# A change to a kernel

A Trainium2 kernel in Tile. Each change is traced through the code before it is run; then its result is given, and at the end why.

## The inputs

From the reference program:

~~~python
D_MODEL = 2048
BATCH = 1
SEQ = 256
DEPTH = 1
SB_HEADS = 8
SB_HEAD_DIM = 128
SB_WIDTH = SB_HEADS * SB_HEAD_DIM
SB_BLOCK = 128
SSD_D_INNER = 2048
SSD_HEAD_DIM = 64
SSD_HEADS = SSD_D_INNER // SSD_HEAD_DIM
SSD_GROUPS = 8
SSD_HEADS_PER_GROUP = SSD_HEADS // SSD_GROUPS
SSD_STATE = 128
SSD_CONV = 4
SSD_CHUNK = 256
SSD_CONV_CH = SSD_D_INNER + 2 * SSD_GROUPS * SSD_STATE
MEM_LEN = 256
MEM_HEADS = 4
MEM_HEAD_DIM = 256
MEM_WIDTH = MEM_HEADS * MEM_HEAD_DIM
N_BRANCHES = 3
NORM_EPS = 1e-6
IN_SPLITS = (SB_WIDTH, SB_WIDTH, SB_WIDTH, SB_WIDTH,
             SSD_D_INNER, SSD_CONV_CH, SSD_HEADS,
             MEM_WIDTH, MEM_WIDTH,
             N_BRANCHES * D_MODEL)
IN_WIDTH = sum(IN_SPLITS)
kernel_name = 'hybrid_stickbreak_ssd_memory_gated'
_drawn_inputs = setup_inputs
def setup_inputs(seed: int = 0) -> dict:
    key = jax.random.key(seed)
    ks = jax.random.split(key, 20)
    def dense(k, fan_in, fan_out):
        return jax.random.normal(k, (DEPTH, fan_in, fan_out), jnp.float32) * fan_in ** -0.5
    def gain(k, dim):
        return 1.0 + 0.02 * jax.random.normal(k, (DEPTH, dim), jnp.float32)
    dt0 = jnp.exp(jax.random.uniform(ks[8], (DEPTH, SSD_HEADS), jnp.float32,
                                     float(np.log(1e-3)), float(np.log(1e-1))))
    dt_bias = dt0 + jnp.log(-jnp.expm1(-dt0))
    a_log = jnp.log(jax.random.uniform(ks[9], (DEPTH, SSD_HEADS), jnp.float32, 1.0, 16.0))
    return {
        'x': jax.random.normal(ks[0], (BATCH, SEQ, D_MODEL), jnp.float32),
        'mem': jax.random.normal(ks[1], (BATCH, MEM_LEN, D_MODEL), jnp.float32),
        'norm_w': gain(ks[2], D_MODEL),
        'mem_norm_w': gain(ks[3], D_MODEL),
        'w_in': dense(ks[4], D_MODEL, IN_WIDTH),
        'b_gate': 0.01 * jax.random.normal(ks[5], (DEPTH, N_BRANCHES * D_MODEL), jnp.float32),
        'conv_w': jax.random.normal(ks[6], (DEPTH, SSD_CONV, SSD_CONV_CH), jnp.float32) * SSD_CONV ** -0.5,
        'conv_b': 0.01 * jax.random.normal(ks[7], (DEPTH, SSD_CONV_CH), jnp.float32),
        'dt_bias': dt_bias,
        'a_log': a_log,
        'd_skip': 1.0 + 0.1 * jax.random.normal(ks[10], (DEPTH, SSD_HEADS), jnp.float32),
        'ssd_norm_w': gain(ks[11], SSD_D_INNER),
        'w_mem_kv': dense(ks[12], D_MODEL, 2 * MEM_WIDTH),
        'w_branch_sb': dense(ks[13], SB_WIDTH, D_MODEL),
        'w_branch_ssd': dense(ks[14], SSD_D_INNER, D_MODEL),
        'w_branch_mem': dense(ks[15], MEM_WIDTH, D_MODEL),
        'w_out': dense(ks[16], D_MODEL, D_MODEL),
        'final_norm_w': 1.0 + 0.02 * jax.random.normal(ks[17], (D_MODEL,), jnp.float32),
    }
def setup_inputs(seed=0):
    import zlib
    import numpy as np
    out = dict(_drawn_inputs(seed))
    spreads = {}
    factors = {'norm_w': 3.555,
     'mem_norm_w': 8.0,
     'b_gate': 26.698,
     'conv_b': 58.076,
     'ssd_norm_w': 48.512,
     'final_norm_w': 8.01,
     'd_skip': 8.0}
    for name, (base, spread) in spreads.items():
        noise = np.random.default_rng([zlib.crc32(name.encode()), seed]).standard_normal(out[name].shape)
        drawn = base * np.exp(spread * noise) if base else spread * noise
        out[name] = __import__('jax').numpy.asarray(drawn.astype(out[name].dtype))
    for name, factor in factors.items():
        out[name] = (out[name] * factor).astype(out[name].dtype)
    return out
~~~

## The kernel

This version passes the check below.

~~~python
import heapq
from collections import deque
from contextlib import ExitStack
import concourse.bass as bass
import concourse.tile as tile
from concourse import mybir
from concourse.masks import make_identity
from concourse._compat import with_exitstack
F32 = mybir.dt.float32
F32R = mybir.dt.float32r
AF = mybir.ActivationFunctionType
ALU = mybir.AluOpType
AX = mybir.AxisListType
P = 128
D = 2048
T = 256
NKT = D // P
GW = 512
KC = 2
KCC = 4
EPS = 1e-6
RAWB = 4
LATE = 3
WARM = 8
LATE_C = 2
NEG = -1.0e30
SB_HEADS = 8
MEM_HEADS = 4
SSD_GROUPS = 8
SSD_HEADS = 32
C_SBQ, C_SBK, C_SBV, C_SBZ = 0, 1024, 2048, 3072
C_SSDZ, C_XBC, C_DT = 4096, 6144, 10240
C_MEMQ, C_MEMZ, C_GATE = 10272, 11296, 12320
@with_exitstack
def trunk_kernel(
    ctx: ExitStack,
    tc: tile.TileContext,
    x, mem, x_cols, mem_cols, w_cols, w_in, b_gate, dt_bias, a_log,
    d_skip, w_mem_kv, w_branch_sb, w_branch_ssd, w_branch_mem,
    w_out, final_norm_w, out,
):
    nc = tc.nc
    const = ctx.enter_context(tc.tile_pool(name="const", bufs=1))
    big = ctx.enter_context(tc.tile_pool(name="big", bufs=16))
    stage = ctx.enter_context(tc.tile_pool(name="stage", bufs=3))
    tmp = ctx.enter_context(tc.tile_pool(name="tmp", bufs=2))
    sm = ctx.enter_context(tc.tile_pool(name="sm", bufs=4))
    dram = ctx.enter_context(tc.tile_pool(name="dram", bufs=1, space=bass.MemoryType.DRAM))
    psA = ctx.enter_context(tc.tile_pool(name="psA", bufs=2, space=bass.MemoryType.PSUM))
    psB = ctx.enter_context(tc.tile_pool(name="psB", bufs=4, space=bass.MemoryType.PSUM))
    cnt = [0]
    def nm(s):
        cnt[0] += 1
        return f"{s}_{cnt[0]}"
    def slot(shape, dt=F32, n="slot"):
        return big.tile(shape, dt, tag="slot", name=nm(n))
    def t4(shape, n="t4"):
        return tmp.tile(shape, F32, tag="t4", name=nm(n), bufs=2)
    def ta(shape, n):
        return tmp.tile(shape, F32, tag="ta", name=nm(n), bufs=4)
    def tb(shape, n, dt=F32):
        return tmp.tile(shape, dt, tag="tb", name=nm(n), bufs=4)
    def tq(shape, n):
        return tmp.tile(shape, F32, tag="tq", name=nm(n), bufs=2)
    def small(shape, n="small"):
        return sm.tile(shape, F32, tag="small", name=nm(n), bufs=12)
    def small2(shape, n):
        return tmp.tile(shape, F32, tag="cu", name=nm(n), bufs=2)
    def bank(shape, n="bank"):
        return psB.tile(shape, F32, tag="bank", name=nm(n))
    ctx.enter_context(tc.manual_schedule())
    wcols = const.tile([P, 192], F32, name="wcols")
    normw, ssdw, convb = wcols[:, 0:16], wcols[:, 16:32], wcols[:, 32:64]
    convw = wcols[:, 64:192].rearrange("p (j i) -> p j i", i=32)
    ones = const.tile([P, P], F32, name="ones")
    nc.gpsimd.memset(ones, 1.0)
    ident = const.tile([P, P], F32, name="ident")
    make_identity(nc, ident)
    mhalf = const.tile([P, 2], F32, name="mhalf")
    nc.gpsimd.memset(mhalf, -0.5)
    warm = bank([P, P], "warm")
    def keep_warm(n):
        for _ in range(n):
            nc.tensor.matmul(warm, ones, ones, start=True, stop=True)
    keep_warm(WARM)
    tri = const.tile([P, P], F32, name="tri")
    nc.gpsimd.affine_select(out=tri, in_=ones, compare_op=ALU.is_ge, fill=0.0,
                            base=0, pattern=[[1, P]], channel_multiplier=-1)
    smask = const.tile([P, P], F32, name="smask")
    past = const.tile([P, P], F32, name="past")
    nc.gpsimd.memset(past, 0.0)
    nc.gpsimd.affine_select(out=smask, in_=past, compare_op=ALU.is_gt, fill=NEG, base=0,
                            pattern=[[1, P]], channel_multiplier=-1)
    nc.gpsimd.affine_select(out=past, in_=ones, compare_op=ALU.is_ge, fill=0.0, base=0,
                            pattern=[[1, P]], channel_multiplier=-1)
    drow = const.tile([P, SSD_HEADS], F32, name="drow")
    rs_mem = const.tile([P, 2], F32, name="rs_mem")
    rs_x = const.tile([P, 2], F32, name="rs_x")
    rbc_m = const.tile([P, T], F32, name="rbc_m")
    rbc_x = const.tile([P, T], F32, name="rbc_x")
    dts = const.tile([P, 2, SSD_HEADS], F32, name="dts")
    nac = const.tile([P, 2, SSD_HEADS], F32, name="nac")
    edge = const.tile([P, 2, SSD_HEADS], F32, name="edge")
    def rsqrt_mean(dst, ss, n, k):
        m = small([P, k], "ms")
        nc.gpsimd.tensor_scalar(m, ss, 1.0 / n, EPS, ALU.mult, ALU.add)
        nc.gpsimd.tensor_tensor(dst, m, mhalf[:, 0:k], ALU.pow)
    def split(*parts):
        for hi, _, src, scale in parts:
            nc.scalar.activation(hi, src, AF.Copy, **({} if scale is None else {"scale": scale}))
        for hi, lo, src, scale in parts:
            h32 = hi.bitcast(F32)
            if scale is None:
                nc.vector.tensor_tensor(lo, src, h32, ALU.subtract)
            else:
                nc.vector.scalar_tensor_tensor(lo, src, scale, h32, ALU.mult, ALU.subtract)
    class Cols:
        def __init__(self, nk, n):
            self.hl = [slot([P, 4, 2, T], F32R, n) for _ in range(nk // 4)]
        def at(self, kt, n=None):
            s = self.hl[kt // 4]
            k = kt % 4 if n is None else slice(kt % 4, kt % 4 + n)
            return s[:, k, 0], s[:, k, 1]
        def both(self, kt):
            return self.hl[kt // 4][:, kt % 4]
    lanes = [deque(), deque()]
    late = []
    now = [0]
    def defer(fn, chunks=LATE):
        cnt[0] += 1
        heapq.heappush(late, (now[0] + chunks, cnt[0], fn))
    def advance(lane):
        while lane:
            try:
                next(lane[0])
                return
            except StopIteration:
                lane.popleft()
    def pump():
        now[0] += 1
        while late and late[0][0] <= now[0]:
            heapq.heappop(late)[2]()
        advance(lanes[now[0] % 2])
    def finish():
        while lanes[0] or lanes[1]:
            for lane in lanes:
                advance(lane)
    def drain():
        while lanes[0] or lanes[1] or late:
            pump()
    def silu(a, chunks=LATE):
        defer(lambda: nc.scalar.activation(a, a, AF.Silu), chunks)
    def load_chunk(w, c0, width, k0, kc):
        raw = stage.tile([P, kc, width], F32, tag="raw", name=nm("raw"), bufs=RAWB)
        nc.sync.dma_start(
            raw, w[k0 * P:(k0 + kc) * P, c0:c0 + width].rearrange("(k p) n -> p k n", p=P))
        return raw
    def gemm_cols(lhs, nk, w, c0, evac):
        acc = psA.tile([P, 2, 2, T], F32, tag="acc", name=nm("acc"), bufs=2)
        for k0 in range(0, nk, KCC):
            raw = load_chunk(w, c0, 2 * P, k0, KCC)
            wh = stage.tile([P, KCC, 2 * P], F32R, tag="wh", name=nm("wh"))
            wl = stage.tile([P, KCC, 2 * P], F32R, tag="wl", name=nm("wl"))
            split((wh, wl, raw, None))
            for kt in range(k0, k0 + KCC):
                first, last = kt == 0, kt == nk - 1
                for b in range(2):
                    nc.tensor.matmul(acc[:, b], wh[:, kt - k0, b * P:(b + 1) * P],
                                     lhs.both(kt), start=first, stop=False,
                                     skip_group_check=True)
                for b in range(2):
                    nc.tensor.matmul(acc[:, b, 1], wl[:, kt - k0, b * P:(b + 1) * P],
                                     lhs.at(kt)[0], start=False, stop=last,
                                     skip_group_check=True)
            pump()
        defer(lambda: evac(acc), LATE_C)
    def fold(dst, acc):
        nc.scalar.activation(dst, acc[:, :, 1], AF.Copy)
        nc.vector.tensor_tensor(dst, acc[:, :, 0], dst, ALU.add)
    def gemm(lhs, nk, w, c0, evac, along=None, sizes=None):
        acc2 = psA.tile([P, 2, GW], F32, tag="acc", name=nm("acc"), bufs=2)
        acc = [acc2[:, 0], acc2[:, 1]]
        k0 = 0
        for kc in sizes or [KC] * (nk // KC):
            raw = load_chunk(w, c0, GW, k0, kc)
            wh = stage.tile([P, kc, GW], F32R, tag="wh", name=nm("wh"))
            wl = stage.tile([P, kc, GW], F32R, tag="wl", name=nm("wl"))
            split((wh, wl, raw, None))
            if along is not None:
                along(k0)
            for j in range(kc):
                kt = k0 + j
                lh, ll = lhs.at(kt)
                first, last = kt == 0, kt == nk - 1
                for t in range(2):
                    a = acc[t]
                    tt = slice(t * P, (t + 1) * P)
                    nc.tensor.matmul(a, lh[:, tt], wh[:, j], start=first, stop=False)
                    nc.tensor.matmul(a, lh[:, tt], wl[:, j], start=False, stop=False)
                    nc.tensor.matmul(a, ll[:, tt], wh[:, j], start=False, stop=last)
            k0 += kc
            pump()
        defer(lambda: evac(acc))
    def to_cols(dst, b0):
        def evac(acc):
            fold(dst[:, b0:b0 + 2], acc)
        return evac
    def to_split_cols(dst, b0, scale=None):
        def evac(acc):
            u = tmp.tile([P, 2, T], F32, tag="cu", name=nm("u"), bufs=2)
            fold(u, acc)
            if scale is not None:
                nc.vector.tensor_tensor(u, u, scale.unsqueeze(1).to_broadcast([P, 2, T]),
                                        ALU.mult)
            defer(lambda: split((*dst.at(b0, 2), u, None)), 1)
        return evac
    def to_split_rows(hi, lo, c0, scales):
        def evac(acc):
            split(*[(hi[:, t, c0:c0 + GW], lo[:, t, c0:c0 + GW], acc[t], scales[:, t:t + 1])
                    for t in range(2)])
        return evac
    def to_rows(dst, c0):
        def evac(acc):
            for t in range(2):
                nc.scalar.activation(dst[:, t, c0:c0 + GW], acc[t], AF.Copy)
        return evac
    def load_cols(src, n):
        raw = [slot([P, 8, T], F32, n) for _ in range(2)]
        def part(k0, k1):
            nc.sync.dma_start(raw[k0 // 8][:, k0 % 8:(k1 - 1) % 8 + 1],
                              src[:, k0 * T:k1 * T].rearrange("p (k t) -> p k t", t=T))
        return raw, part
    def split_cols(raw, dst, w, k0):
        split(*[(*dst.at(k), raw[k // 8][:, k % 8], w[:, k:k + 1]) for k in (k0, k0 + 1)])
    def load_rows(src, q):
        r = t4([P, 2, GW], "rows")
        nc.scalar.dma_start(
            r, src[:, q * GW:(q + 1) * GW].rearrange("(t p) n -> p t n", p=P))
        return r
    def squares(r, ss, q):
        for t in range(2):
            nc.scalar.activation(r[:, t], r[:, t], AF.Square, accum_out=ss[:, t, q:q + 1])
    def scale_steps(rs, rbc, ss):
        ms = small([P, 2], "ms")
        nc.vector.tensor_reduce(ms, ss, AX.X, ALU.add)
        nc.vector.tensor_scalar(ms, ms, 1.0 / D, EPS, ALU.mult, ALU.add)
        nc.gpsimd.tensor_tensor(rs, ms, mhalf, ALU.pow)
        yield
        dg = tq([P, 2, P], "dg")
        for t in range(2):
            nc.vector.tensor_scalar(dg[:, t], ident, rs[:, t:t + 1], None, ALU.mult)
        yield
        pb = bank([P, T], "rbc")
        nc.tensor.matmul(pb, ones, dg.rearrange("p t k -> p (t k)"), start=True, stop=True)
        yield
        nc.vector.tensor_copy(rbc, pb)
        yield
    memT = Cols(NKT, "memT")
    hT = Cols(NKT, "hT")
    mraw, mload = load_cols(mem_cols[:, NKT:], "mraw")
    xraw, xload = load_cols(x_cols, "xraw")
    ss_m = const.tile([P, 2, 4], F32, name="ss_m")
    ss_x = const.tile([P, 2, 4], F32, name="ss_x")
    kT = Cols(8, "kT")
    vh = slot([P, 2, 1024], F32R, "vh")
    vl = slot([P, 2, 1024], F32R, "vl")
    def along0(k0):
        if k0 == 0:
            split((*memT.at(0), mem0, memw[:, 0:1]))
            mload(1, 2)
        elif k0 < 4:
            split((*memT.at(k0), mraw[0][:, k0], memw[:, k0:k0 + 1]))
            mload(k0 + 1, k0 + (3 if k0 == 3 else 2))
        else:
            split_cols(mraw, memT, memw, k0)
            if k0 < 14:
                mload(k0 + 2, k0 + 4)
        if k0 == 6:
            nc.sync.dma_start(wcols, w_cols)
            nc.sync.dma_start(drow, d_skip.partition_broadcast(P))
        if k0 >= 8:
            q = k0 // 2 - 4
            r = load_rows(mem, q)
            defer(lambda: squares(r, ss_m, q), 2)
    def along1(k0):
        if k0 < 8:
            q = k0 // 2
            r = load_rows(x, q)
            defer(lambda: squares(r, ss_x, q), 2)
            if q == 3:
                defer(lambda: scale_x(scale_steps(rs_x, rbc_x, ss_x)), 3)
        xload(k0, k0 + 2)
    x_ready = []
    def scale_x(steps):
        for _ in steps:
            defer(lambda: scale_x(steps), 1)
            return
        for k in range(0, NKT, 2):
            defer(lambda k=k: scale_pair(k), 3 * k // 4)
    def scale_pair(k):
        part = xraw[k // 8][:, k % 8:k % 8 + 2]
        nc.vector.tensor_tensor(part, part, rbc_x.unsqueeze(1).to_broadcast([P, 2, T]),
                                ALU.mult)
        split_cols(xraw, hT, normw, k)
        x_ready.append(k)
    head = tb([P, NKT + T], "head")
    memw, mem0 = head[:, 0:NKT], head[:, NKT:]
    nc.scalar.dma_start(head, mem_cols[:, 0:NKT + T])
    nc.scalar.preload_act_table_set("silu_and_others")
    def later(acc):
        lanes[0].append(scale_steps(rs_mem, rbc_m, ss_m))
        defer(lambda: to_split_rows(vh, vl, 0, rs_mem)(acc), 4)
    gemm(memT, NKT, w_mem_kv, 1024, later, along=along0,
         sizes=[1] * 4 + [2] * 6)
    gemm(memT, NKT, w_mem_kv, 1024 + GW, to_split_rows(vh, vl, GW, rs_mem), along=along1)
    for g in range(4):
        gemm_cols(memT, NKT, w_mem_kv, 2 * g * P, to_split_cols(kT, 2 * g, rbc_m))
    finish()
    assert len(x_ready) == NKT // 2
    acT = dram.tile([SSD_HEADS, T], F32, name="acT")
    def dt_steps():
        w = t4([P, 10, 2, SSD_HEADS], "dtw")
        xv, ab, den, r, z, po, adt = (w[:, i] for i in range(7))
        av, dtb, arow, fold = w[:, 7, 0], w[:, 8, 0], w[:, 8, 1], w[0:64, 9, 0]
        nc.scalar.dma_start(dtb, dt_bias.partition_broadcast(P))
        nc.scalar.dma_start(arow, a_log.partition_broadcast(P))
        nc.gpsimd.tensor_tensor(fold, ident[0:64, 0:32], ident[0:64, 32:64], ALU.add)
        acc = bank([64, T], "dtp")
        for kt in range(NKT):
            for i, part in enumerate(hT.at(kt)):
                nc.tensor.matmul(acc, wd2[:, kt].rearrange("p a b -> p (a b)"), part,
                                 start=(kt + i == 0), stop=(kt == NKT - 1 and i == 1))
            if kt % 4 == 3:
                yield
        dT = tq([64, T], "dT")
        nc.vector.tensor_copy(dT, acc)
        yield
        acc = bank([P, 2, SSD_HEADS], "dtr")
        for t in range(2):
            nc.tensor.matmul(acc[:, t], dT[:, t * P:(t + 1) * P], fold, start=True, stop=True)
        yield
        nc.vector.tensor_tensor(xv, acc, dtb.unsqueeze(1).to_broadcast([P, 2, SSD_HEADS]),
                                ALU.add)
        nc.scalar.activation(ab, xv, AF.Abs)
        nc.scalar.activation(ab, ab, AF.Exp, scale=-1.0)
        nc.scalar.activation(av, arow, AF.Exp)
        yield
        nc.vector.tensor_scalar(den, ab, 2.0, None, ALU.add)
        nc.vector.reciprocal(r, den)
        nc.vector.tensor_tensor(r, r, ab, ALU.mult)
        nc.vector.tensor_tensor(z, r, r, ALU.mult)
        nc.vector.tensor_scalar(po, z, 2.0 / 19.0, 2.0 / 17.0, ALU.mult, ALU.add)
        for k in range(15, 0, -2):
            nc.vector.tensor_tensor(po, po, z, ALU.mult)
            nc.vector.tensor_scalar(po, po, 2.0 / k, None, ALU.add)
            if k % 4 == 3:
                yield
        nc.vector.tensor_tensor(po, po, r, ALU.mult)
        nc.vector.scalar_tensor_tensor(dts.rearrange("p a b -> p (a b)"),
                                       xv.rearrange("p a b -> p (a b)"), 0.0,
                                       po.rearrange("p a b -> p (a b)"), ALU.max, ALU.add)
        nc.vector.tensor_tensor(adt, dts, av.unsqueeze(1).to_broadcast([P, 2, SSD_HEADS]),
                                ALU.mult)
        yield
        ps = bank([P, 3, SSD_HEADS], "acps")
        nc.tensor.matmul(ps[:, 0], tri, adt[:, 0], start=True, stop=True)
        nc.tensor.matmul(ps[:, 1], tri, adt[:, 1], start=True, stop=True)
        nc.tensor.matmul(ps[:, 2], ones, adt[:, 0], start=True, stop=True)
        yield
        nc.vector.tensor_copy(nac, ps[:, 0:2])
        nc.vector.tensor_tensor(edge[:, 0], nac[:, 0], ps[:, 2], ALU.subtract)
        nc.vector.tensor_scalar(edge[:, 1], nac[:, 1], -1.0, None, ALU.mult)
        nc.scalar.activation(edge, edge, AF.Exp)
        yield
        pt = bank([SSD_HEADS, T], "act")
        for t in range(2):
            nc.tensor.transpose(pt[:, t * P:(t + 1) * P], nac[:, t], ident)
        yield
        at = tq([SSD_HEADS, T], "at")
        nc.vector.tensor_scalar(at, pt, -1.0, None, ALU.mult)
        nc.scalar.dma_start(acT, at)
        yield
    wdt = tb([P, NKT, SSD_HEADS], "wdt")
    nc.sync.dma_start(wdt, w_in[:, C_DT:C_DT + SSD_HEADS].rearrange("(k p) n -> p k n", p=P))
    wd2 = tmp.tile([P, NKT, 2, SSD_HEADS], F32R, tag="t4", name=nm("wd2"), bufs=2)
    def start_dt():
        split((wd2[:, :, 0], wd2[:, :, 1], wdt, None))
        lanes[0].append(dt_steps())
    defer(start_dt, 4)
    qM = Cols(8, "qM")
    zM = slot([P, 8, T], F32, "zM")
    zS = slot([P, 8, T], F32, "zS")
    for g in range(4):
        gemm_cols(hT, NKT, w_in, C_MEMQ + 2 * g * P, to_split_cols(qM, 2 * g))
    for dst, c0 in ((zM, C_MEMZ), (zS, C_SBZ)):
        for g in range(4):
            gemm_cols(hT, NKT, w_in, c0 + 2 * g * P, to_cols(dst, 2 * g))
    oM = Cols(8, "oM")
    def mem_head(h):
        lg = bank([P, 2, T], "mlg")
        for t in range(2):
            for d in range(2):
                qh, ql = (a[:, t * P:(t + 1) * P] for a in qM.at(2 * h + d))
                kh, kl = kT.at(2 * h + d)
                nc.tensor.matmul(lg[:, t], qh, kh, start=(d == 0), stop=False)
                nc.tensor.matmul(lg[:, t], qh, kl, start=False, stop=False)
                nc.tensor.matmul(lg[:, t], ql, kh, start=False, stop=(d == 1))
        yield
        mx = small([P, 2], "mx")
        nc.vector.tensor_reduce(mx, lg, AX.X, ALU.max)
        nmx = small([P, 2], "nmx")
        nc.vector.tensor_scalar(nmx, mx, -1.0 / 16.0, None, ALU.mult)
        pr = ta([P, 2, T], "mpr")
        sums = small([P, 2], "sums")
        for t in range(2):
            nc.scalar.activation(pr[:, t], lg[:, t], AF.Exp, bias=nmx[:, t:t + 1],
                                 scale=1.0 / 16.0, accum_out=sums[:, t:t + 1])
        rec = small([P, 2], "rec")
        nc.vector.reciprocal(rec, sums)
        for t in range(2):
            nc.vector.tensor_scalar(pr[:, t], pr[:, t], rec[:, t:t + 1], None, ALU.mult)
        yield
        pp = bank([P, 2, T], "mpp")
        for m in range(2):
            for t in range(2):
                nc.tensor.transpose(pp[:, m, t * P:(t + 1) * P], pr[:, t, m * P:(m + 1) * P],
                                    ident)
        yield
        ph = tb([P, 2, T], "mph", F32R)
        pl = tb([P, 2, T], "mpl", F32R)
        split((ph, pl, pp, None))
        yield
        po = bank([P, 2, T], "mpo")
        for d in range(2):
            for m in range(2):
                cs = slice(h * T + d * P, h * T + (d + 1) * P)
                nc.tensor.matmul(po[:, d], vh[:, m, cs], ph[:, m], start=(m == 0), stop=False)
                nc.tensor.matmul(po[:, d], vh[:, m, cs], pl[:, m], start=False, stop=False)
                nc.tensor.matmul(po[:, d], vl[:, m, cs], ph[:, m], start=False, stop=(m == 1))
        yield
        o = tq([P, 2, T], "mo")
        nc.vector.tensor_tensor(o, po, zM[:, 2 * h:2 * h + 2], ALU.mult)
        split((*oM.at(2 * h, 2), o, None))
        yield
    def start_mem():
        nc.scalar.preload_act_table_set("natural_log_exp_and_others")
        for h in range(MEM_HEADS):
            lanes[1 - h % 2].append(mem_head(h))
    for i, z in enumerate((zM, zS)):
        for q in range(2):
            silu(z[:, 4 * q:4 * q + 4], LATE + 2 * i + q)
    defer(start_mem, LATE + 4)
    qS = slot([P, 8, T], F32, "qS")
    kS = slot([P, 8, T], F32, "kS")
    vS = slot([P, 2, 1024], F32, "vS")
    for dst, c0 in ((qS, C_SBQ), (kS, C_SBK)):
        for g in range(4):
            gemm_cols(hT, NKT, w_in, c0 + 2 * g * P, to_cols(dst, 2 * g))
    for g in range(2):
        gemm(hT, NKT, w_in, C_SBV + g * GW, to_rows(vS, g * GW))
    oS = Cols(8, "oS")
    ra = const.tile([P, P], F32R, name="ra")
    rb = const.tile([P, P], F32R, name="rb")
    def sb_head(h):
        hs = slice(h * P, (h + 1) * P)
        lg = bank([P, 3, P], "slg")
        nc.tensor.matmul(lg[:, 0:3:2], kS[:, h, 0:P], qS[:, h], start=True, stop=True)
        nc.tensor.matmul(lg[:, 1], kS[:, h, P:T], qS[:, h, P:T], start=True, stop=True)
        yield
        lm = ta([P, 3, P], "lm")
        nc.vector.scalar_tensor_tensor(lm[:, 0:2], lg[:, 0:2], 128.0 ** -0.5,
                                       smask.unsqueeze(1).to_broadcast([P, 2, P]),
                                       ALU.mult, ALU.add)
        nc.vector.tensor_scalar(lm[:, 2], lg[:, 2], 128.0 ** -0.5, None, ALU.mult)
        yield
        sp = t4([P, 3, P], "sp")
        nc.scalar.activation(sp, lm, AF.Abs)
        nc.scalar.activation(sp, sp, AF.Exp, scale=-1.0)
        nc.scalar.activation(sp, sp, AF.Ln, bias=ones[:, 0:1])
        yield
        nc.vector.scalar_tensor_tensor(sp, lm, 0.0, sp, ALU.max, ALU.add)
        nc.gpsimd.tensor_tensor(lm, lm, sp, ALU.subtract)
        yield
        sph = tb([P, 3, P], "sph", F32R)
        spl = tb([P, 3, P], "spl", F32R)
        split((sph, spl, sp, None))
        yield
        cu = bank([P, 4, P], "scu")
        for i, a in enumerate((sph, spl)):
            nc.tensor.matmul(cu[:, 0:3], ra, a, start=(i == 0), stop=False,
                             skip_group_check=True)
            nc.tensor.matmul(cu[:, 2:4], rb, a[:, 1:3], start=False, stop=(i == 1),
                             skip_group_check=True)
        yield
        nc.vector.tensor_tensor(lm, lm, cu[:, 0:3], ALU.subtract)
        yield
        nc.scalar.activation(lm, lm, AF.Exp)
        yield
        po = bank([P, T], "spo")
        nc.tensor.matmul(po, vS[:, 0, hs], lm[:, 0:3:2], start=True, stop=False,
                         skip_group_check=True)
        nc.tensor.matmul(po[:, P:T], vS[:, 1, hs], lm[:, 1], start=False, stop=True,
                         skip_group_check=True)
        yield
        o = tq([P, T], "so")
        nc.vector.tensor_tensor(o, po, zS[:, h], ALU.mult)
        split((*oS.at(h), o, None))
        yield
    def start_sb():
        nc.gpsimd.tensor_tensor(tri, ones, tri, ALU.subtract)
        nc.scalar.activation(ra, tri, AF.Copy)
        nc.scalar.activation(rb, ones, AF.Copy)
        for h in range(SB_HEADS):
            lanes[h % 2].append(sb_head(h))
    defer(start_sb)
    zD = [slot([P, D], F32, "zD") for _ in range(2)]
    def z_evac(c0):
        def evac(acc):
            for t in range(2):
                nc.scalar.activation(zD[t][:, c0:c0 + GW], acc[t], AF.Copy)
        return evac
    for g in range(4):
        gemm(hT, NKT, w_in, C_SSDZ + g * GW, z_evac(g * GW))
    cT = [slot([P, 8, T], F32, "cT") for _ in range(4)]
    def conv_evac(i0):
        def evac(acc):
            u = tmp.tile([P, 2, T], F32, tag="cu", name=nm("cu"), bufs=2)
            fold(u, acc)
            for b in range(2):
                defer(lambda b=b: taps(u[:, b], i0 + b), 1 + 2 * b)
        def taps(u, i):
            a = cT[i // 8][:, i % 8]
            nc.vector.tensor_scalar(a, u, convw[:, 3, i:i + 1], convb[:, i:i + 1], ALU.mult,
                                    ALU.add)
            for s in range(1, 4):
                nc.vector.scalar_tensor_tensor(a[:, s:T], u[:, 0:T - s],
                                               convw[:, 3 - s, i:i + 1], a[:, s:T],
                                               ALU.mult, ALU.add)
        return evac
    waiting = [zD[i // 2][:, (i % 2) * 1024:(i % 2 + 1) * 1024] for i in range(4)]
    for i, g in enumerate((4, 5, 6, 7, 0, 1, 2, 3)):
        for j in range(2):
            gemm_cols(hT, NKT, w_in, C_XBC + g * GW + 2 * j * P, conv_evac(4 * g + 2 * j))
        waiting.append(cT[g // 2][:, 4 * (g % 2):4 * (g % 2) + 4])
        if i >= 4:
            for j in range(3):
                silu(waiting.pop(0), 10 if not waiting else 1 + j)
    oD = []
    ssd_done = []
    def ssd_group(g):
        heads = slice(4 * g, 4 * g + 4)
        cs = slice(g * T, (g + 1) * T)
        xp = bank([P, 2, T], "xp")
        for b in range(2):
            i = 2 * g + b
            for t in range(2):
                nc.tensor.transpose(xp[:, t, b * P:(b + 1) * P],
                                    cT[i // 8][:, i % 8, t * P:(t + 1) * P], ident)
        dec = []
        for h0 in (4 * g, 4 * g + 2):
            d = ta([P, 2, 2, P], "dec")
            nc.scalar.dma_start(d.rearrange("p h q t -> p h (q t)"),
                                acT[h0:h0 + 2].partition_broadcast(P))
            dec.append(d)
        yield
        xn = tb([P, 2, T], "xn")
        nc.scalar.activation(xn, xp, AF.Copy)
        xs = tb([P, 2, T], "xs")
        xe = tq([P, 3, P], "xe")
        by_head = lambda a: a.rearrange("p (h c) -> p h c", c=64)
        wide = lambda a: a[:, heads].unsqueeze(2).to_broadcast([P, 4, 64])
        xoff = xe[:, 0:2].rearrange("p a b -> p (a b)")
        for t in range(2):
            nc.gpsimd.tensor_tensor(by_head(xs[:, t]), by_head(xn[:, t]), wide(dts[:, t]),
                                    ALU.mult)
            nc.gpsimd.tensor_tensor(by_head(xn[:, t]), by_head(xn[:, t]), wide(drow), ALU.mult)
        nc.gpsimd.tensor_tensor(by_head(xoff), by_head(xs[:, 0]), wide(edge[:, 0]), ALU.mult)
        cb = bank([P, 4, P], "cb")
        bT, cTT = cT[2], cT[3]
        nc.tensor.matmul(cb[:, 0:2], bT[:, g, 0:P], cTT[:, g], start=True, stop=True)
        nc.tensor.matmul(cb[:, 2], bT[:, g, P:T], cTT[:, g, P:T], start=True, stop=True)
        yield
        for i, d in enumerate(dec):
            for e in range(2):
                for q in range(2):
                    h = 4 * g + 2 * i + e
                    nc.vector.tensor_scalar(d[:, e, q], d[:, e, q], nac[:, q, h:h + 1], 0.0,
                                            ALU.add, ALU.min)
        yield
        for d in dec:
            nc.scalar.activation(d, d, AF.Exp)
        yield
        nc.scalar.activation(xe[:, 2], cb[:, 1], AF.Copy)
        cbm = small2([P, 2, P], "cbm")
        nc.vector.tensor_tensor(cbm, cb[:, 0:3:2], past.unsqueeze(1).to_broadcast([P, 2, P]),
                                ALU.mult)
        for d in dec:
            nc.vector.tensor_tensor(d, d, cbm.unsqueeze(1).to_broadcast([P, 2, 2, P]),
                                    ALU.mult)
        yield
        y = bank([P, 2, T], "y")
        for e in range(4):
            xc = slice(e * 64, (e + 1) * 64)
            for q in range(2):
                nc.tensor.matmul(y[:, q, xc], dec[e // 2][:, e % 2, q], xs[:, q, xc], start=True, stop=True)
        off = bank([P, T], "off")
        nc.tensor.matmul(off, xe[:, 2], xoff, start=True, stop=True)
        yield
        nc.vector.tensor_tensor(by_head(xoff), by_head(off), wide(edge[:, 1]), ALU.mult)
        nc.vector.tensor_tensor(xn[:, 1], xn[:, 1], xoff, ALU.add)
        nc.vector.tensor_tensor(xn, y, xn, ALU.add)
        ss = small([P, 2], "gss")
        for t in range(2):
            nc.vector.tensor_tensor(xn[:, t], xn[:, t], zD[t][:, cs], ALU.mult)
        yield
        for t in range(2):
            nc.scalar.activation(xs[:, t], xn[:, t], AF.Square, accum_out=ss[:, t:t + 1])
        rs = small([P, 2], "grs")
        rsqrt_mean(rs, ss, T, 2)
        yield
        for t in range(2):
            nc.scalar.activation(zD[t][:, cs], xn[:, t], AF.Copy, scale=rs[:, t:t + 1])
        ssd_done.append(g)
        yield
    def ssd_cols(g):
        while len(ssd_done) < SSD_GROUPS:
            yield
        if not oD:
            oD.append(Cols(NKT, "oD"))
        ot = bank([P, 2, T], "dot")
        for b in range(2):
            c = (2 * g + b) * P
            for t in range(2):
                nc.tensor.transpose(ot[:, b, t * P:(t + 1) * P], zD[t][:, c:c + P], ident)
        yield
        split(*[(*oD[0].at(2 * g + b), ot[:, b], ssdw[:, 2 * g + b:2 * g + b + 1])
                for b in range(2)])
        yield
    def start_ssd():
        for i in range(SSD_GROUPS):
            lanes[i % 2].append(ssd_group(i))
        for i in range(SSD_GROUPS):
            lanes[i % 2].append(ssd_cols(i))
    defer(start_ssd, 8)
    merged = [slot([P, D], F32, "merged") for _ in range(2)]
    mT = []
    def merged_cols(k0):
        ps = bank([P, 2, T], "mt")
        for j in range(2):
            for t in range(2):
                nc.tensor.transpose(ps[:, j, t * P:(t + 1) * P],
                                    merged[t][:, (k0 + j) * P:(k0 + j + 1) * P], ident)
        defer(lambda: split((*mT[0].at(k0, 2), ps, None)), 2)
    def gate_evac(c0, sig):
        nc.scalar.dma_start(sig[:, 0], b_gate[c0:c0 + GW].partition_broadcast(P))
        def evac(acc):
            for t in (1, 0):
                nc.vector.tensor_tensor(sig[:, t], acc[t], sig[:, 0], ALU.add)
            defer(lambda: nc.scalar.activation(sig, sig, AF.Sigmoid), 1)
        return evac
    def branch_evac(br, g, sig):
        cs = slice(g * GW, (g + 1) * GW)
        def evac(acc):
            for t in range(2):
                if br == 0:
                    nc.vector.tensor_tensor(merged[t][:, cs], acc[t], sig[:, t], ALU.mult)
                else:
                    nc.vector.tensor_tensor(sig[:, t], acc[t], sig[:, t], ALU.mult)
                    nc.gpsimd.tensor_tensor(merged[t][:, cs], merged[t][:, cs], sig[:, t],
                                            ALU.add)
            if br == 2:
                for pr in range(2):
                    defer(lambda pr=pr: merged_cols(4 * g + 2 * pr), 1)
        return evac
    branches = ((4096, oM, 8, w_branch_mem), (0, oS, 8, w_branch_sb), (2048, None, 16, w_branch_ssd))
    for br, (g0, src, nk, wb) in enumerate(branches):
        if br == 2:
            finish()
            mT.append(Cols(NKT, "mT"))
            src = oD[0]
        for g in range(4):
            sig = t4([P, 2, GW], "sig")
            gemm(hT, NKT, w_in, C_GATE + g0 + g * GW, gate_evac(g0 + g * GW, sig))
            gemm(src, nk, wb, g * GW, branch_evac(br, g, sig))
    yo = [slot([P, D], F32, "yo") for _ in range(2)]
    fw = slot([P, D], F32, "fw")
    nc.scalar.dma_start(fw, final_norm_w.partition_broadcast(P))
    ssy = const.tile([P, 2, 5], F32, name="ssy")
    msy = const.tile([P, 2], F32, name="msy")
    def out_half(t, g, acc, xr):
        cs = slice(g * GW, (g + 1) * GW)
        nc.vector.tensor_tensor(yo[t][:, cs], acc, xr, ALU.add)
        junk = tq([P, GW], "junk")
        nc.scalar.activation(junk, yo[t][:, cs], AF.Square, accum_out=ssy[:, t, g:g + 1])
        nc.gpsimd.tensor_tensor(yo[t][:, cs], yo[t][:, cs], fw[:, cs], ALU.mult)
        if g == 2:
            s1 = small([P, 1], "fs")
            nc.vector.tensor_reduce(s1, ssy[:, t, 0:3], AX.X, ALU.add)
            nc.vector.tensor_scalar(msy[:, t:t + 1], s1, 1.0 / D, EPS, ALU.mult, ALU.add)
    def last_cols(t, cs, acc, xr):
        for c in range(cs.start, cs.stop, T):
            yc = yo[t][:, 3 * GW + c:3 * GW + c + T]
            nc.vector.tensor_tensor(yc, acc[:, c - cs.start:c - cs.start + T], xr[:, c:c + T],
                                    ALU.add)
            junk = tq([P, T], "junk")
            q = ssy[:, t, 3 + c // T:4 + c // T]
            nc.scalar.activation(junk, yc, AF.Square, accum_out=q)
            nc.gpsimd.tensor_scalar(msy[:, t:t + 1], q, 1.0 / D, msy[:, t:t + 1], ALU.mult,
                                    ALU.add)
            nc.vector.tensor_tensor(yc, yc, fw[:, 3 * GW + c:3 * GW + c + T], ALU.mult)
    def write_out(t):
        rs = small([P, 1], "frs")
        nc.gpsimd.tensor_tensor(rs, msy[:, t:t + 1], mhalf[:, 0:1], ALU.pow)
        for c0, c1, eng, dma in ((0, 512, nc.vector, nc.sync), (512, 896, nc.scalar, nc.scalar),
                                 (896, 1408, nc.vector, nc.sync),
                                 (1408, 1664, nc.scalar, nc.scalar),
                                 (1664, 2048, nc.vector, nc.sync)):
            o = yo[t][:, c0:c1]
            if eng is nc.vector:
                eng.tensor_scalar(o, o, rs, None, ALU.mult)
            else:
                eng.activation(o, o, AF.Copy, scale=rs)
            dma.dma_start(out[t * P:(t + 1) * P, c0:c1], o)
    def x_chunk(g):
        xr = t4([P, 2, GW], "xr")
        nc.scalar.dma_start(
            xr, x[:, g * GW:(g + 1) * GW].rearrange("(t p) n -> p t n", p=P))
        return xr
    def out_evac(g):
        xr = x_chunk(g)
        def evac(acc):
            for t in range(2):
                out_half(t, g, acc[t], xr[:, t])
        return evac
    for g in range(3):
        gemm(mT[0], NKT, w_out, g * GW, out_evac(g))
    g = 3
    xr = x_chunk(g)
    his, los = [], []
    for k0 in range(0, NKT, KC):
        if k0 % 4 == 0:
            his.append(slot([P, 4, GW], F32R, "wlh"))
            los.append(slot([P, 4, GW], F32R, "wll"))
        raw = load_chunk(w_out, g * GW, GW, k0, KC)
        split((his[-1][:, k0 % 4:k0 % 4 + KC], los[-1][:, k0 % 4:k0 % 4 + KC], raw, None))
    drain()
    for t in range(2):
        tt = slice(t * P, (t + 1) * P)
        for cs in (slice(0, GW),) if t == 0 else (slice(0, T), slice(T, GW)):
            acc = psA.tile([P, 2, GW], F32, tag="acc", name=nm("acc"),
                           bufs=2)[:, 0, 0:cs.stop - cs.start]
            for kt in range(NKT):
                lh, ll = mT[0].at(kt)
                wh, wl = his[kt // 4][:, kt % 4, cs], los[kt // 4][:, kt % 4, cs]
                nc.tensor.matmul(acc, lh[:, tt], wh, start=(kt == 0), stop=False)
                nc.tensor.matmul(acc, lh[:, tt], wl, start=False, stop=False)
                nc.tensor.matmul(acc, ll[:, tt], wh, start=False, stop=(kt == NKT - 1))
            last_cols(t, cs, acc, xr[:, t])
        write_out(t)
_INS = ['x', 'mem', 'x_cols', 'mem_cols', 'w_cols', 'w_in', 'b_gate', 'dt_bias', 'a_log', 'd_skip',
        'w_mem_kv', 'w_branch_sb', 'w_branch_ssd', 'w_branch_mem', 'w_out',
        'final_norm_w']
_OUT = ((T, D), 'float32')
def lay_out(inputs):
    import numpy as _np
    a = {}
    for name, v in inputs.items():
        v = _np.ascontiguousarray(v)
        a[name] = v if name == 'final_norm_w' else v.reshape(v.shape[1:])
    for name in ('x', 'mem'):
        a[name + '_cols'] = a[name].T.reshape(NKT, P, T).transpose(1, 0, 2).reshape(P, -1)
    a['mem_cols'] = _np.concatenate([a['mem_norm_w'].reshape(-1, P).T, a['mem_cols']], axis=1)
    a['w_cols'] = _np.concatenate([a[n].reshape(-1, P).T for n in
                                   ('norm_w', 'ssd_norm_w', 'conv_b', 'conv_w')], axis=1)
    return {n: _np.ascontiguousarray(a[n]) for n in _INS}
def kernel(**inputs):
    import concourse.bacc as _bacc
    from concourse.bass_utils import run_bass_kernel_spmd as _run
    nc = _bacc.Bacc("TRN2", target_bir_lowering=False, num_devices=1)
    arrays, args = {}, []
    for name, a in lay_out(inputs).items():
        arrays[f"in_{name}_dram"] = a
        args.append(nc.dram_tensor(f"in_{name}_dram", a.shape, mybir.dt.from_np(a.dtype),
                                   kind="ExternalInput").ap())
    o = nc.dram_tensor("out_0_dram", _OUT[0], F32, kind="ExternalOutput").ap()
    with tile.TileContext(nc) as tc:
        trunk_kernel(tc, *args, o)
    r = _run(nc, [arrays], core_ids=[0])
    return r.results[0]["out_0_dram"].reshape(1, T, D)
~~~

## The check

Each version is built for the chip and then run in the instruction-level simulator with its race detector on. The run must end, and the outputs must be finite and agree with the reference within bounds. A version can fail by a data race, a semaphore race, a deadlock, NaN or inf, wrong values, a read of memory that it has not written, or a refusal by the build. The simulator fills memory that was never written with NaN and refuses most reads of bytes that still belong to an earlier tile. Tile gives a tile its slot at its first write; tiles of one tag take their slots in the order in which the code first writes them, while other ready work may be reordered; a deadlock over slots is found when the kernel is built.

## Change 1, to the kernel above

~~~diff
--- before.py
+++ after.py
@@ -155,9 +155,11 @@
         nc.sync.dma_start(
             raw, w[k0 * P:(k0 + kc) * P, c0:c0 + width].rearrange("(k p) n -> p k n", p=P))
         return raw
-    def gemm_cols(lhs, nk, w, c0, evac):
+    def gemm_cols(lhs, nk, w, c0, evac, ready=None):
         acc = psA.tile([P, 2, 2, T], F32, tag="acc", name=nm("acc"), bufs=2)
         for k0 in range(0, nk, KCC):
+            if ready is not None:
+                ready(k0)
             raw = load_chunk(w, c0, 2 * P, k0, KCC)
             wh = stage.tile([P, KCC, 2 * P], F32R, tag="wh", name=nm("wh"))
             wl = stage.tile([P, KCC, 2 * P], F32R, tag="wl", name=nm("wl"))
@@ -233,13 +235,18 @@
     def split_cols(raw, dst, w, k0):
         split(*[(*dst.at(k), raw[k // 8][:, k % 8], w[:, k:k + 1]) for k in (k0, k0 + 1)])
     def load_rows(src, q):
+        cs = slice(q * GW, (q + 1) * GW)
+        if q % 2:
+            r = [ta([P, GW], "rows") for _ in range(2)]
+            for t in range(2):
+                nc.scalar.dma_start(r[t], src[t * P:(t + 1) * P, cs])
+            return r
         r = t4([P, 2, GW], "rows")
-        nc.scalar.dma_start(
-            r, src[:, q * GW:(q + 1) * GW].rearrange("(t p) n -> p t n", p=P))
-        return r
+        nc.scalar.dma_start(r, src[:, cs].rearrange("(t p) n -> p t n", p=P))
+        return [r[:, t] for t in range(2)]
     def squares(r, ss, q):
         for t in range(2):
-            nc.scalar.activation(r[:, t], r[:, t], AF.Square, accum_out=ss[:, t, q:q + 1])
+            nc.scalar.activation(r[t], r[t], AF.Square, accum_out=ss[:, t, q:q + 1])
     def scale_steps(rs, rbc, ss):
         ms = small([P, 2], "ms")
         nc.vector.tensor_reduce(ms, ss, AX.X, ALU.add)
@@ -278,37 +285,41 @@
         if k0 == 6:
             nc.sync.dma_start(wcols, w_cols)
             nc.sync.dma_start(drow, d_skip.partition_broadcast(P))
-        if k0 >= 8:
-            q = k0 // 2 - 4
-            r = load_rows(mem, q)
-            defer(lambda: squares(r, ss_m, q), 2)
+        if k0 >= 10:
+            row_squares(mem, ss_m, k0 // 2 - 5)
+    def row_squares(src, ss, q):
+        r = load_rows(src, q)
+        defer(lambda: squares(r, ss, q), 3)
     def along1(k0):
-        if k0 < 8:
-            q = k0 // 2
-            r = load_rows(x, q)
-            defer(lambda: squares(r, ss_x, q), 2)
-            if q == 3:
-                defer(lambda: scale_x(scale_steps(rs_x, rbc_x, ss_x)), 3)
-        xload(k0, k0 + 2)
+        if k0 == 0:
+            row_squares(mem, ss_m, 3)
+        elif k0 < 10:
+            row_squares(x, ss_x, k0 // 2 - 1)
+        elif k0 == 10:
+            defer(lambda: scale_x(scale_steps(rs_x, rbc_x, ss_x)), 3)
+            for k in range(0, NKT, 4):
+                defer(lambda k=k: xload(k, k + 4), 1 + k // 2)
     x_ready = []
     def scale_x(steps):
         for _ in steps:
             defer(lambda: scale_x(steps), 1)
             return
         for k in range(0, NKT, 2):
-            defer(lambda k=k: scale_pair(k), 3 * k // 4)
+            defer(lambda k=k: scale_pair(k), 1 + 7 * k // 8)
     def scale_pair(k):
         part = xraw[k // 8][:, k % 8:k % 8 + 2]
         nc.vector.tensor_tensor(part, part, rbc_x.unsqueeze(1).to_broadcast([P, 2, T]),
                                 ALU.mult)
         split_cols(xraw, hT, normw, k)
         x_ready.append(k)
+    def wait_x(k0):
+        assert len(x_ready) >= k0 // 2 + 2, (k0, x_ready)
     head = tb([P, NKT + T], "head")
     memw, mem0 = head[:, 0:NKT], head[:, NKT:]
     nc.scalar.dma_start(head, mem_cols[:, 0:NKT + T])
     nc.scalar.preload_act_table_set("silu_and_others")
     def later(acc):
-        lanes[0].append(scale_steps(rs_mem, rbc_m, ss_m))
+        defer(lambda: lanes[0].append(scale_steps(rs_mem, rbc_m, ss_m)), 1)
         defer(lambda: to_split_rows(vh, vl, 0, rs_mem)(acc), 4)
     gemm(memT, NKT, w_mem_kv, 1024, later, along=along0,
          sizes=[1] * 4 + [2] * 6)
@@ -316,7 +327,6 @@
     for g in range(4):
         gemm_cols(memT, NKT, w_mem_kv, 2 * g * P, to_split_cols(kT, 2 * g, rbc_m))
     finish()
-    assert len(x_ready) == NKT // 2
     acT = dram.tile([SSD_HEADS, T], F32, name="acT")
     def dt_steps():
         w = t4([P, 10, 2, SSD_HEADS], "dtw")
@@ -391,7 +401,8 @@
     zM = slot([P, 8, T], F32, "zM")
     zS = slot([P, 8, T], F32, "zS")
     for g in range(4):
-        gemm_cols(hT, NKT, w_in, C_MEMQ + 2 * g * P, to_split_cols(qM, 2 * g))
+        gemm_cols(hT, NKT, w_in, C_MEMQ + 2 * g * P, to_split_cols(qM, 2 * g),
+                  ready=None if g else wait_x)
     for dst, c0 in ((zM, C_MEMZ), (zS, C_SBZ)):
         for g in range(4):
             gemm_cols(hT, NKT, w_in, c0 + 2 * g * P, to_cols(dst, 2 * g))
~~~

### Trace

1. Hunks in order.
 - `gemm_cols` gains `ready`, called before each chunk's load.
 - `load_rows` keeps a `t4` tile for even q. For odd q it takes two `ta` tiles of [128,512]. It returns a list of two.
 - `squares` indexes that list with `r[t]`.
 - `along0` starts the mem rows at k0=10 through a new `row_squares`, with delay 3.
 - `along1` does mem quarter 3, then the four x quarters. At k0=10 it defers `scale_x` and four `xload` calls of 4 k-tiles each.
 - `scale_x` spaces its pairs by `1 + 7 * k // 8`.
 - `wait_x` is a trace-time assert.
 - `later` appends the mem scale lane one pump later.
 - The assert after `finish()` goes, and the first qM `gemm_cols` gets `ready=wait_x`.

2. The pump clock comes first, since everything hangs on it. The first gemm has sizes `[1]*4+[2]*6`, so k0 = 0,1,2,3,4,6,8,10,12,14 run with `now` = 0..9, and ten pumps leave `now`=10. The second gemm has eight chunks with `now` = 10..17. The four kT column gemms take four pumps each, 18 to 34. The qM gemm starts at 34.

3. Is `ss_m` complete before it is reduced? Mem q=0,1,2 load at `now` 7,8,9 and their squares run at pumps 10,11,12. `along1(0)` loads q=3 at `now`=10, with squares at 13. `later` was deferred at 10 by `LATE`=3, so it also runs at 13, with the smaller count and therefore before squares q=3. Its lane append is now deferred by 1, to pump 14. At pump 14 the `late` heap is served before `advance(lanes[0])`, so the reduce of `ss_m` is traced at 14, after all four columns are written. Without that one-pump delay the lane would still first advance at 14, lane 0 being even.

4. Readers of the mem scale: `rs_mem` is written at 14; `to_split_rows(vh, vl, 0, rs_mem)` runs at 13+4=17, and the second V half at 18+3=21. `rbc_m` follows lane steps 14,16,18,20, with the copy at 20. The first kT evac comes at 22+`LATE_C`=24. Every reader comes after its writer in the trace, and the dependency tracking turns that into waits.

5. Is `ss_x` complete? x rows: k0=2,4,6,8 give q = 0..3 at `now` 11,12,13,14, with squares at 14,15,16,17. `along1(10)` runs at `now`=15, and `scale_x` is deferred to 18. Squares q=3 at 17 precede the reduce at 18. The generator then steps at 19 (dg), 20 (matmul), 21 (`rbc_x` copy). At 22 it is exhausted and the pair loop runs. So `rbc_x` is written at 21.

6. Are the x columns loaded before scaling? `xload` delays are `1 + k // 2` for k=0,4,8,12: 1,3,5,7, giving pumps 16,18,20,22. Destination slices are `k0 % 8:(k1 - 1) % 8 + 1` = 0:4, 4:8, 0:4, 4:8 of `raw[0],raw[0],raw[1],raw[1]`, with 4*256 source columns each. All 16 k-tiles are covered exactly once.

7. Pairs: `1 + 7 * k // 8` for k=0,2,..,14 gives 1,2,4,6,8,9,11,13, so pumps 23,24,26,28,30,31,33,35. The earliest pair (23) follows the last load (22). Pair k=14 lands at 35, after `finish()` at 34, which is why the old assert had to go.

8. Does that late pair leave a read of unwritten `hT`? The qM gemm g=0 runs k0=0 at `now`=34, when seven pairs are done and 2 are needed. At k0=4, `now`=35 and all eight are done, against 4 needed. k0=8 needs 6, and k0=12 at `now`=37 needs 8. The matmuls on kt=14,15 are traced after pump 35, so `x_ready.append(k)` has already run for 14 and the assert holds. `ready=None if g else wait_x` gives `wait_x` only at g=0. `start_dt` is deferred at 34 by 4, to 38, so `dt_steps` also reads a complete `hT`. Nothing else reads `hT` before that.

9. Slots for `t4` (2): mem q0 at 7, freed by squares at 10; mem q2 at 9, freed at 12; x q0 at 11 takes the first; x q2 at 13 takes the second, freed at 16. The next users are `wd2` at 38 and `dtw` after it. Each new first write is traced after the squares that release its slot, so for its slot a DMA on the ACT queue waits only on earlier ACT work.

10. Slots for `ta` (4): mem q1 takes two at 8 (freed 11), mem q3 two at 10 (freed 13), x q1 two at 12, reusing q1's, and x q3 two at 14, reusing q3's. Sizes: 512*4 = 2048 bytes, equal to the existing `ta` tiles `mpr` [2,256] and `dec` [2,2,128]. The pool does not grow. `mpr` comes only after `start_mem`, long after.

11. `slot` tag: memT 4 + hT 4 + mraw 2 + xraw 2 + kT 2 + vh + vl = 16, exactly `bufs=16`. Later first writes of xraw and hT therefore never wait for a slot. The seventeenth, qM, is first written at 34+4+2+1=41, after mraw and xraw have had their last readers (35). Could kT's interleaving with hT matter? All fit, so order is harmless.

12. PSUM: acc of the first gemm is read at 17, and the third acc is first written at `now`=18; the second is read at 21 and the fourth written at 22. Banks: the two `rbc` tiles are taken at 18 and 20, with four available. `tq` dg tiles at 16 and 19 use two slots. `dT` arrives after 38.

13. Operands: `nc.scalar.dma_start(r[t], src[t * P:(t + 1) * P, cs])` moves [128,512] on both sides. `activation(r[t], r[t], AF.Square, accum_out=ss[:, t, q:q + 1])` is an in-place fp32 SBUF op, as before. Per the Trainium skill's DMA page, landing is known only by the full completion count; Tile supplies that wait through the tracked read of `r[t]`, so no hand-made semaphore is involved.

14. Closures: `row_squares` binds `src, ss, q, r` per call, so deferred lambdas do not share a later q. `lambda k=k` binds k. `row_squares` is defined before the first `gemm` call that uses it. The heap keys stay unique, since `cnt` rises with each defer.

15. Weighing: the riskiest new access is the qM matmul on the last `hT` k-tiles, now filled after `finish()`. It is closed by pump 35 against `now`=37, with the assert `len(x_ready) >= k0 // 2 + 2` true on each trip. Arithmetic is unchanged apart from where rows are staged. The forecast is a pass.

Verdict before the run: it passes the check (chance of passing: 95 in 100).

### Result

The version passed the check. It also gave the right result on a Trainium2 chip.

## Why change 1 passed

A near version deadlocked:

~~~text
DeadlockException: Deadlock detected!
Tile rows_54_329 (needed by I-330, InstDMACopy from kernel.py::239) is waiting for a slot of tag 't4' of pool 'tmp' (bufs=2); all of that tag's slots are held by rows_44_280, rows_49_305.
Tile raw_81_438 (needed by I-439, InstDMACopy from kernel.py::155) is waiting for a slot of tag 'raw' of pool 'stage' (bufs=4); all of that tag's slots are held by raw_58_346, raw_63_368, raw_68_390, raw_75_412.
If the tiles on a line above must be live at the same time, raise bufs= for their tag or give some of them another tag.
  line 792, in kernel: with tile.TileContext(nc) as tc:
~~~

From that version to this one:

~~~diff
--- before.py
+++ after.py
@@ -236,11 +236,16 @@
         split(*[(*dst.at(k), raw[k // 8][:, k % 8], w[:, k:k + 1]) for k in (k0, k0 + 1)])
     def load_rows(src, q):
+        cs = slice(q * GW, (q + 1) * GW)
+        if q % 2:
+            r = [ta([P, GW], "rows") for _ in range(2)]
+            for t in range(2):
+                nc.scalar.dma_start(r[t], src[t * P:(t + 1) * P, cs])
+            return r
         r = t4([P, 2, GW], "rows")
-        nc.scalar.dma_start(
-            r, src[:, q * GW:(q + 1) * GW].rearrange("(t p) n -> p t n", p=P))
-        return r
+        nc.scalar.dma_start(r, src[:, cs].rearrange("(t p) n -> p t n", p=P))
+        return [r[:, t] for t in range(2)]
     def squares(r, ss, q):
         for t in range(2):
-            nc.scalar.activation(r[:, t], r[:, t], AF.Square, accum_out=ss[:, t, q:q + 1])
+            nc.scalar.activation(r[t], r[t], AF.Square, accum_out=ss[:, t, q:q + 1])
     def scale_steps(rs, rbc, ss):
         ms = small([P, 2], "ms")
~~~

The place most easily broken is the slot count of the row tiles. `row_squares` loads a quarter each chunk and defers `squares` by 3. `along0` runs before `pump()`, so the load at `now`=9 is traced before the squares of the load at `now`=7, which run at pump 10. Three quarters are therefore live at once, while `t4` has `bufs=2`.

The near version put them all in `t4`. Its message says `rows_54_329` waits while `rows_44_280` and `rows_49_305` hold both slots. These match the loads at `now`=9, 7 and 8. The load is `nc.scalar.dma_start`, and the squares that free those slots are `nc.scalar.activation`, traced later on the same queue. Under `manual_schedule()` the waiting load therefore likely blocks its own releasers. The `raw` line follows: the high-half copies in `split` also run on `nc.scalar`, so four `raw` tiles stay unread and `raw_81_438` finds none free.

Here `if q % 2:` sends odd quarters to two `ta` tiles each. `t4` holds at most mem q0 and q2, and x q0 at 11 follows the squares at 10. `ta` peaks at 2+2=4 at `now`=10, equal to its `bufs=4`; x q1 at 12 follows the squares at 11. That the third tile waits because the two named tiles hold every `t4` slot is the message's; the loads and delays are the code's.

The trace in hindsight. Step 9 decided it: it places each `t4` reuse after the squares that release the slot, on the same ACT queue; step 10 does the same for `ta`. Recounted, mem loads fall at 7 to 10 and x loads at 11 to 14, with squares three pumps later, as written. The pair schedule 23 to 35, the asserts of step 8 and the 16 slots of step 11 also hold. Step 15 ranks the late `hT` pairs as riskiest, though the near run shows the row slots were the tighter place. The passing run settles the slot order and the `wait_x` timing. No step rested on left-out lines.

To carry over. When the delay between a tile's load and its last reader grows, count how many tiles of that tag are live before the first release, and compare with `bufs`, above all when the load and the releasing reader are issued on the same in-order queue.
